# A change to a kernel

A Trainium2 kernel in Tile. Each change is traced through the code before it is run; then its result is given, and at the end why.

## The inputs

From the reference program:

~~~python
D_MODEL = 1024
BATCH = 1
SEQ = 1024
DEPTH = 1
CHUNK = 64
MIX_W = D_MODEL
FOX_W = MIX_W // 2
LRU_W = MIX_W - FOX_W
FOX_HEADS = 8
FOX_HD = FOX_W // FOX_HEADS
LRU_BLOCKS = 8
LRU_BW = LRU_W // LRU_BLOCKS
LRU_C = 8.0
CONV_K = 4
D_FF = 4 * D_MODEL
Q_BLOCK = 128
LN_EPS = 1e-5
DN_ALPHA = (2.0 * DEPTH) ** 0.25
DN_BETA = (8.0 * DEPTH) ** -0.25
Q_OFF = 0
K_OFF = Q_OFF + FOX_W
V_OFF = K_OFF + FOX_W
LX_OFF = V_OFF + FOX_W
LG_OFF = LX_OFF + LRU_W
FG_OFF = LG_OFF + LRU_W
IN_COLS = FG_OFF + FOX_HEADS
kernel_name = "fox_rglru_macaron_deepnorm_block"
_drawn_inputs = setup_inputs
def setup_inputs(seed: int = 0) -> dict:
    key = jax.random.key(seed)
    ks = iter(jax.random.split(key, 32))
    f32 = jnp.float32
    def nrm(shape, scale):
        return jax.random.normal(next(ks), shape, f32) * scale
    d_in, d_ff = D_MODEL ** -0.5, D_FF ** -0.5
    x = jax.random.normal(next(ks), (BATCH, SEQ, D_MODEL), f32)
    w_in = nrm((DEPTH, D_MODEL, IN_COLS), d_in)
    w_in = w_in.at[:, :, V_OFF:V_OFF + FOX_W].multiply(DN_BETA)
    a0 = jax.random.uniform(next(ks), (DEPTH, LRU_W), f32, 0.9, 0.999)
    p = a0 ** (1.0 / LRU_C)
    lru_lambda = jnp.log(p) - jnp.log1p(-p)
    return {
        "x": x,
        "ffn1_w_gate": nrm((DEPTH, D_MODEL, D_FF), d_in),
        "ffn1_w_up": nrm((DEPTH, D_MODEL, D_FF), d_in),
        "ffn1_w_down": nrm((DEPTH, D_FF, D_MODEL), d_ff * DN_BETA),
        "ln1_g": 1.0 + nrm((DEPTH, D_MODEL), 0.02),
        "ln1_b": nrm((DEPTH, D_MODEL), 0.02),
        "w_in": w_in,
        "b_forget": 3.0 + nrm((DEPTH, FOX_HEADS), 0.1),
        "conv_w": nrm((DEPTH, CONV_K, LRU_W), CONV_K ** -0.5),
        "conv_b": nrm((DEPTH, LRU_W), 0.02),
        "rg_wa": nrm((DEPTH, LRU_BLOCKS, LRU_BW, LRU_BW), LRU_BW ** -0.5),
        "rg_ba": nrm((DEPTH, LRU_BLOCKS, LRU_BW), 0.02),
        "rg_wx": nrm((DEPTH, LRU_BLOCKS, LRU_BW, LRU_BW), LRU_BW ** -0.5),
        "rg_bx": nrm((DEPTH, LRU_BLOCKS, LRU_BW), 0.02),
        "lru_lambda": lru_lambda,
        "w_out": nrm((DEPTH, MIX_W, D_MODEL), (MIX_W ** -0.5) * DN_BETA),
        "ln2_g": 1.0 + nrm((DEPTH, D_MODEL), 0.02),
        "ln2_b": nrm((DEPTH, D_MODEL), 0.02),
        "ffn2_w_gate": nrm((DEPTH, D_MODEL, D_FF), d_in),
        "ffn2_w_up": nrm((DEPTH, D_MODEL, D_FF), d_in),
        "ffn2_w_down": nrm((DEPTH, D_FF, D_MODEL), d_ff * DN_BETA),
        "ln3_g": 1.0 + nrm((DEPTH, D_MODEL), 0.02),
        "ln3_b": nrm((DEPTH, D_MODEL), 0.02),
    }
def setup_inputs(seed=0):
    import zlib
    import numpy as np
    out = dict(_drawn_inputs(seed))
    spreads = {}
    factors = {'ln1_g': 2.671,
     'b_forget': 64.0,
     'rg_ba': 30.05,
     'rg_bx': 28.697,
     'ln2_g': 2.831,
     'ln2_b': 2.847,
     'ln3_g': 7.538,
     'ln3_b': 7.769}
    for name, (base, spread) in spreads.items():
        noise = np.random.default_rng([zlib.crc32(name.encode()), seed]).standard_normal(out[name].shape)
        drawn = base * np.exp(spread * noise) if base else spread * noise
        out[name] = __import__('jax').numpy.asarray(drawn.astype(out[name].dtype))
    for name, factor in factors.items():
        out[name] = (out[name] * factor).astype(out[name].dtype)
    return out
~~~

## The kernel

This version passes the check below. Parts that the changes do not touch are left out, as marked.

~~~python
import math
from contextlib import ExitStack, contextmanager, nullcontext
import concourse.bass as bass
import concourse.tile as tile
from concourse import mybir
from concourse._compat import with_exitstack
from concourse.masks import make_identity
F32 = mybir.dt.float32
F32R = mybir.dt.float32r
I32 = mybir.dt.int32
AF = mybir.ActivationFunctionType
ALU = mybir.AluOpType
PSUM = bass.MemoryType.PSUM
DRAM = bass.MemoryType.DRAM
P = 128
D = 1024
T = 1024
FF = 4096
KT = D // P
NT = T // P
H = 512
FOX = 512
HEADS = 8
Q_OFF, K_OFF, V_OFF, LX_OFF, LG_OFF, FG_OFF = 0, 512, 1024, 1536, 2048, 2560
ALPHA = 2.0 ** 0.25
EPS = 1e-5
VW = 256 + 2 * HEADS
PRODUCTS = {
# ... lines 29 to 36 left out
GELU_C = math.sqrt(2.0 / math.pi)
LINE = 64
ENGINES = {mybir.EngineType.PE, mybir.EngineType.DVE, mybir.EngineType.Activation}
EDGE = 56
def f32(ap):
    return ap.bitcast(F32)
class Block:
    def __init__(self, ctx, tc):
# ... lines 45 to 47 left out
        def pool(name, bufs=1, **kw):
            return ctx.enter_context(tc.tile_pool(name=name, bufs=bufs, **kw))
        self.edge = pool("edge", side="right")
        self.edge.tile([P, EDGE], F32, name="edge")
        self.const = pool("const")
        self.rawp = pool("rawp", 2)
# ... lines 54 to 57 left out
        self.ident = self.const.tile([P, P], F32, name="ident")
        make_identity(nc, self.ident)
        self.eps = self.const.tile([P, 1], F32, name="eps")
        nc.vector.memset(self.eps, EPS)
    @contextmanager
    def pool(self, name, bufs=1, **kw):
        with self.tc.tile_pool(name=self.nm(name), bufs=bufs, reuse_waits="tile", **kw) as p:
            yield p
    @contextmanager
    def banks(self):
        with self.pool("bank", 6, space=PSUM) as ps, self.pool("sum", 2, space=PSUM) as xs:
            self.sum_bank = lambda: xs.tile([P, H], F32, tag="x", name=self.nm("x"))
            yield lambda: ps.tile([P, H], F32, tag="b", name=self.nm("b"))
    def issue_behind(self, later, earlier):
        self.tc.add_manual_dep(later.ins, earlier.ins.name, mybir.DependencyInfo(mybir.DependencyClass.NoSync, mybir.DependencyReason.DATA),
                               reason="issue_behind")
    def fetch(self, dst, src):
        if self.fetched is None:
            self.fetched = self.nc.sync.dma_start(dst, src)
        else:
            with self.tc.issue_after(self.fetched.ins):
                self.fetched = self.nc.sync.dma_start(dst, src)
    def row(self):
        return self.rowp.tile([P, D], F32, tag="row", name=self.nm("row"))
    def open_acc(self, src, half):
        if half == 0:
            self.acc = [self.row() for _ in range(NT)]
        for i in range(4 * half, 4 * half + 4):
            self.fetch(self.acc[i], src[i * P:(i + 1) * P, :])
            self.scale_acc(i)
    def scale_acc(self, i):
        self.nc.scalar.activation(self.acc[i], self.acc[i], AF.Copy, scale=ALPHA)
    @contextmanager
    def psum(self):
        with self.pool("psS", 2, space=PSUM) as self.psS, self.pool("psA", 4, space=PSUM) as self.psA:
            yield
    def nm(self, s):
        self.n += 1
        return f"{s}_{self.n}"
    def s_tile(self):
        return self.psS.tile([P, 2, H], F32, tag="s", name=self.nm("s"))
    def s_banks(self):
        s = self.s_tile()
        return iter([s[:, 0, :], s[:, 1, :]]).__next__
    def a_tile(self):
        return self.psA.tile([P, H], F32, tag="a", name=self.nm("a"))
    def raw(self, shape):
        return self.rawp.tile(shape, F32, tag="raw", name=self.nm("raw"))
    def split(self, src, shape, pool, tag):
        nc = self.nc
        hi = pool.tile(shape, F32R, tag=tag, name=self.nm("hi"))
        lo = pool.tile(shape, F32R, tag=tag, name=self.nm("lo"))
        nc.scalar.copy(hi, src)
        nc.vector.tensor_tensor(lo, src, f32(hi), ALU.subtract)
        return hi, lo
    def split_ws(self, src, k):
        hi, lo = (self.wsp.tile([P, 4 * VW], F32R, tag="ws", name=self.nm("w"))[:, 0:D].rearrange("p (k c) -> p k c", k=k) for _ in range(2))
        self.nc.scalar.copy(hi, src)
        self.nc.vector.tensor_tensor(lo, src, f32(hi), ALU.subtract)
        return hi, lo
    def mm3(self, out, lhs, rhs, first, last, goes_on=False):
        mm = self.nc.tensor.matmul
        (ah, al), (bh, bl) = lhs, rhs
        mm(out, ah, bh, start=first, stop=False, skip_group_check=goes_on)
        mm(out, ah, bl, start=False, stop=False, skip_group_check=goes_on)
        mm(out, al, bh, start=False, stop=last, skip_group_check=goes_on)
    def open_xT(self, pool, half):
        self.xT[half] = [[pool.tile([P, 4, H], F32R, tag=f"w{2 * n + l}", name=self.nm("xT")) for l in range(2)] for n in range(2)]
    def x_parts(self, half, k):
        return tuple(t[:, k % 4, :] for t in self.xT[half][k // 4])
    def to_xT(self, i, in_s):
        nc = self.nc
        cols = slice((i % 4) * P, (i % 4 + 1) * P)
        bank = self.s_banks() if in_s else self.a_tile
        for half in range(2):
            xh, xl = (t[:, :, cols] for t in self.xT[i // 4][half])
            pt = self.transposed(self.acc[i], half, bank)
            nc.scalar.copy(xh, pt)
            self.mark = nc.vector.tensor_tensor(xl, pt, f32(xh), ALU.subtract)
        self.scale_acc(i)
    def load_gb(self, g, b, gb):
        for t, v in zip(gb, (g, b)):
            self.fetch(t, bass.AP(tensor=v.tensor, offset=v.offset, ap=[[0, P], [1, D]]))
        self.nc.gpsimd.tensor_scalar(gb[0], gb[0], -1.0, 1.0, op0=ALU.mult, op1=ALU.mult)
        self.gb = gb
    def layer_norm(self, i, done=None):
        nc, v, gb = self.nc, self.nc.vector, self.gb
        a = self.acc[i]
        st = self.small.tile([P, 2, 6], F32, tag="st", name=self.nm("st"))
        for j in range(2):
            v.bn_stats(st[:, j, :], a[:, j * H:(j + 1) * H])
        s = self.small.tile([P, 8], F32, tag="ln", name=self.nm("ln"))
# ... lines 150 to 161 left out
    def project(self, out, w, half, wsl=slice(0, P)):
        for k in range(KT):
            self.mm3(out, (w[0][:, k, wsl], w[1][:, k, wsl]), self.x_parts(half, k), k == 0, k == KT - 1)
    def down_tile(self, i, f_tiles, scale, halves=(0, 1)):
        ts = slice(i * P, (i + 1) * P)
        for d in halves:
            ds = slice(d * H, (d + 1) * H)
            pa = self.a_tile()
            for n, (h, w) in enumerate(f_tiles):
                self.mm3(pa, tuple(v[:, ts] for v in h), tuple(v[:, ds] for v in w), n == 0, n == len(f_tiles) - 1)
            self.nc.vector.scalar_tensor_tensor(self.acc[i][:, ds], pa, scale, self.acc[i][:, ds], op0=ALU.mult, op1=ALU.add)
    def open_blocks(self, pool, names):
        for n in names:
            t = tuple(pool.tile([P, KT if n == "1" else 4, H], F32R, name=self.nm("A" + n)) for _ in range(2))
            if n == "1":
                self.A["11"] = tuple(v[:, 0:4, :] for v in t)
                self.A["12"] = tuple(v[:, 4:KT, :] for v in t)
            else:
                self.A[n] = t
    def transposed(self, rows, half, bank):
        pt = bank()
        for k in range(4):
            c = (4 * half + k) * P
            self.nc.tensor.transpose(pt[:, k * P:(k + 1) * P], rows[:, c:c + P], self.ident)
        return pt.rearrange("p (k t) -> p k t", t=P)
    def block_parts(self, name, j, src):
        hi, lo = (t[:, :, j * P:(j + 1) * P] for t in self.A[name])
        self.nc.scalar.copy(hi, src)
        self.nc.vector.tensor_tensor(lo, src, f32(hi), ALU.subtract)
    def block_1(self, j, half, rows, bank):
        self.block_parts(("11", "12")[half], j, self.transposed(rows, half, bank))
    def gu_views(self, *ws):
        return [w.rearrange("(k p) f -> p k f", p=P) for w in ws]
    def first_raws(self, *ws):
        raws = [self.raw([P, KT, 2 * P]) for _ in ws]
        def load(half):
            ks = slice(4 * half, 4 * half + 4)
            for r, w in zip(raws, self.gu_views(*ws)):
                self.nc.sync.dma_start(r[:, ks, :], w[:, ks, 0:2 * P])
        return raws, load
    def gate_up(self, wg, wu, h_d, rows, bank, tp, wsp, raws, later=None, aside=None, js=(0, 1, 2, 3)):
        nc, v = self.nc, self.nc.vector
        A = self.A
        def block(dt=F32):
            return wsp.tile([P, 4, P], dt, tag="ws", name=self.nm("ws"))
        def two_blocks():
            return block(F32R), block(F32R)
        def parts(src, to=None):
            hi, lo = to or two_blocks()
            nc.scalar.copy(hi, src)
            v.tensor_tensor(lo, src, f32(hi), ALU.subtract)
            return hi, lo
        def less(x, y):
            t = tp.tile([P, 4, P], F32, tag="t", name=self.nm("t"))
            v.tensor_tensor(t, x, y, ALU.subtract)
            return t
        def quarters(r):
            return r[:, 0:4, 0:P], r[:, 0:4, P:], r[:, 4:KT, 0:P], r[:, 4:KT, P:]
        def weights(pair, view, w):
            r = self.raw([P, KT, 2 * P])
            nc.sync.dma_start(r, view[:, :, pair * 2 * P:(pair + 1) * 2 * P])
            b11, b12, b21, b22 = quarters(r)
            w["11"] = parts(b11)
            w["21"] = parts(b21)
            t1 = less(b12, b11)
            t2 = less(b22, t1)
            w["t2"] = parts(t2)
            w["t1"] = parts(t1)
            w["t3"] = parts(less(b22, b12))
            w["22"] = parts(b22)
            w["t4"] = parts(less(b21, t2))
        def first_pair(g, u):
            both = g, u
            q = {m: quarters(r) for m, r in zip(both, raws)}
            r1, r2 = rows[0:4], rows[4:NT]
            late = []
            def put(to, src):
                hi, lo = to
                late.append((lo, src, hi))
                return nc.scalar.copy(hi, src)
            def do(n=1):
                for _ in range(n):
                    lo, src, hi = late.pop(0)
                    v.tensor_tensor(lo, src, f32(hi), ALU.subtract)
            def place(name, j):
                return tuple(x[:, :, j * P:(j + 1) * P] for x in A[name])
            def fill(m, n, src):
                m.w[n] = homes[n, m] if (n, m) in homes else two_blocks()
                return put(m.w[n], src)
            homes = {(n, m): two_blocks() for n in ("11", "21", "t1") for m in both}
            t21 = [block() for _ in range(4)]
            t1, t2, t4, t3 = {}, {}, {}, {}
            if later:
                for j in range(4):
                    put(place("11", j), self.transposed(r1[j], 0, bank))
                    do()
                put(place("12", 0), self.transposed(r1[0], 1, bank))
                fill(g, "11", q[g][0])
                do()
                for j in (1, 2):
                    put(place("12", j), self.transposed(r1[j], 1, bank))
                    do()
                fill(u, "11", q[u][0])
                do()
                put(place("12", 3), self.transposed(r1[3], 1, bank))
                do(2)
            else:
                for m in both:
                    fill(m, "11", q[m][0])
                do(2)
            g.sum, u.sum = self.sum_bank(), self.sum_bank()
            g.product("11", "11", g.sum, True)
            t1[g] = less(q[g][1], q[g][0])
            fill(g, "21", q[g][2])
            t1[u] = less(q[u][1], q[u][0])
            do()
            fill(u, "21", q[u][2])
            u.product("11", "11", u.sum, True)
            s = [block() for _ in range(4)]
            casts = [fill(g, "t1", t1[g])]
            do()
            if later:
                nc.scalar.copy(g.s1, g.sum)
            casts += [fill(u, "t1", t1[u])]
            do()
            t2[g] = less(q[g][3], t1[g])
            do()
            t2[u] = less(q[u][3], t1[u])
            a22, two = {}, {}
            def add_two(m):
                v.tensor_tensor(m.c[0], two[m], m.s1, ALU.add)
            def put_22(*js):
                for j in js:
                    put(place("22", j), a22[j])
            for n, j in enumerate(js):
                copy = nc.scalar.copy(t21[j], self.transposed(r2[j], 0, bank))
                a22[j] = self.transposed(r2[j], 1, bank)
                if n == 0 and later:
                    nc.scalar.copy(u.s1, u.sum)
                if n:
                    put(place("s1", js[n - 1]), s[js[n - 1]])
                if n == 1 and not later:
                    for m in both:
                        self.issue_behind(nc.scalar.copy(m.s1, m.sum), copy)
                v.tensor_tensor(s[j], a22[j], t21[j], ALU.add)
                if n:
                    do()
            put(place("s1", js[3]), s[js[3]])
            two[g] = g.product("21", "12")
            put_22(js[0])
            do(2)
            two[u] = u.product("21", "12")
            add_two(g)
            if later:
                later()
            put_22(*js[1:])
            g.z = g.product("t1", "s1")
            do(3)
            a11 = [self.transposed(r1[j], 0, bank) for j in range(2)]
            u.z = u.product("t1", "s1")
            add_two(u)
            a11 += [self.transposed(r1[j], 0, bank) for j in (2, 3)]
            for m in both:
                t4[m] = less(q[m][2], t2[m])
            fill(g, "t4", t4[g])
            fill(u, "t4", t4[u])
            do(2)
            nc.scalar.copy(g.s5, g.z)
            four = {g: g.product("t4", "22")}
            def s2(j):
                v.tensor_tensor(s[j], s[j], a11[j], ALU.subtract)
                put(place("s2", j), s[j])
            def s3(j):
                v.tensor_tensor(t21[j], a11[j], t21[j], ALU.subtract)
                put(place("s3", j), t21[j])
            s2(0)
            s3(0)
            s2(1)
            do(2)
            four[u] = u.product("t4", "22")
            nc.scalar.copy(u.s5, u.z)
            s2(2)
            do()
            s2(3)
            do()
            fill(g, "t2", t2[g])
            do()
            fill(u, "t2", t2[u])
            do()
            nc.scalar.copy(g.c[2], four[g])
            g.product("t2", "s2", g.sum)
            s3(1)
            do()
            u.product("t2", "s2", u.sum)
            nc.scalar.copy(u.c[2], four[u])
            s3(2)
            do()
            s3(3)
            do()
            for m in both:
                t3[m] = less(q[m][3], q[m][1])
            a12 = [self.transposed(r1[j], 1, bank) for j in range(4)]
            fill(g, "t3", t3[g])
            do()
            fill(u, "t3", t3[u])
            do()
            fill(g, "22", q[g][3])
            do()
            fill(u, "22", q[u][3])
            do(2)
            def s4(j):
                v.tensor_tensor(s[j], a12[j], s[j], ALU.subtract)
                put(place("s4", j), s[j])
            def add_seven(m):
                v.tensor_tensor(m.c[3], m.sum, m.s5, ALU.add)
                v.tensor_tensor(m.c[2], m.c[2], m.sum, ALU.add)
            nc.scalar.copy(g.u, g.sum)
            s4(0)
            nc.scalar.copy(u.u, u.sum)
            g.product("t3", "s3", g.sum)
            s4(1)
            do()
            for m in both:
                v.tensor_tensor(m.u, m.u, m.s5, ALU.add)
            s4(2)
            do()
            u.product("t3", "s3", u.sum)
            s4(3)
            do()
            add_seven(g)
            do()
            three = {m: m.product("22", "s4") for m in both}
            add_seven(u)
            for m in both:
                v.tensor_tensor(m.c[1], three[m], m.u, ALU.add)
        class Matrix:
            def __init__(m, rows, s1, u, s5):
                m.w, m.s1, m.u, m.s5 = {}, s1, u, s5
                m.c = [r[:, k * H:(k + 1) * H] for k in range(2) for r in rows]
            def product(m, n, a, x=None, new=False):
                if x is None:
                    x, new = bank(), True
                for k in range(4):
                    self.mm3(x, tuple(t[:, k, :] for t in m.w[n]), tuple(t[:, k, :] for t in A[a]), new and k == 0, k == 3, not new)
                return x
            def one(m):
                m.sum = self.sum_bank()
                m.product("11", "11", m.sum, True)
                nc.scalar.copy(m.s1, m.sum)
            def two(m):
                v.tensor_tensor(m.c[0], m.product("21", "12"), m.s1, ALU.add)
            def six(m):
                nc.scalar.copy(m.u, m.product("t2", "s2", m.sum))
            def five(m):
                m.z = m.product("t1", "s1")
                nc.scalar.copy(m.s5, m.z)
            def seven(m):
                v.tensor_tensor(m.c[3], m.product("t3", "s3", m.sum), m.s5, ALU.add)
            def three(m):
                v.tensor_tensor(m.c[1], m.product("22", "s4", m.z), m.u, ALU.add)
            def four(m):
                self.last_copy = nc.scalar.copy(m.c[2], m.product("t4", "22", m.sum))
        def silu(g):
            for t in g:
                nc.scalar.activation(t, t, AF.Silu)
        def halves(r):
            return r[:, 0:H], r[:, H:]
        pending = None
        for pair in range(FF // P // 2):
# ... lines 431 to 451 left out
            def end(pair=pair, finish=finish):
                store = finish()
                if aside is not None and pair == 2:
                    with self.tc.issue_after(store.ins):
                        aside()
            if pair == 0:
                with self.tc.manual_schedule(engines=ENGINES) if later else nullcontext():
                    first_pair(gate, up)
                silu((g0, g1))
# ... lines 461 to 464 left out
            for m in (gate, up):
# ... lines 466 to 470 left out
                def pending(m=m, gate=gate, g=(g0, g1), end=end, last=pair == FF // P // 2 - 1):
                    m.four()
                    if m is gate:
                        silu(g)
                    elif not last:
                        end()
        pending()
        return finish
    def down_ffn(self, wd, h_d, ln, order, vp, wp, finish, src, hooks, tail, homes, after=None):
# ... lines 480 to 482 left out
        with self.pool("dn_gb") as gp, self.pool("dn_b") as bp, self.pool("dn_t", 2) as tp:
# ... lines 484 to 486 left out
            def load(slot):
                if slot >= NQ * len(order):
                    return
                n, q = divmod(slot, NQ)
                idx, (b, c, _), _ = PRODUCTS[order[n]]
                raws[slot] = self.raw([P, 4, H])
                self.fetch(raws[slot], h_d[q][idx].rearrange("f p t -> p f t"))
                for name in (b, c):
                    if name and (name, q) not in blocks:
                        t = blocks[name, q] = places[name].tile([P, 4, H], F32, tag=f"w{q}", name=self.nm("wd"))
                        j = int(name[1]) - 1
                        self.fetch(t, wd_v[int(name[0]) - 1][:, 4 * q:4 * q + 4, j * H:(j + 1) * H])
            def parts(src, home, first):
                if home:
                    t = places[home[0]].tile([P, 4, H], F32R, tag=home[1], name=self.nm("ws"))
                    hi, lo = t[:, 0:2, :], t[:, 2:4, :]
                else:
                    hi, lo = (self.wsp.tile([P, 4 * VW], F32R, tag="ws", name=self.nm("ws"))[:, 0:2 * H]
                              .rearrange("p (k c) -> p k c", k=2) for _ in range(2))
                cast = nc.scalar.copy(hi, src)
                if first:
                    self.issue_behind(self.last_copy, cast)
                self.mark = v.tensor_tensor(lo, src, f32(hi), ALU.subtract)
                return [(hi[:, k, :], lo[:, k, :]) for k in range(2)]
            def operands(n, f):
                q, j = divmod(f, 4)
                k = (f - 4 * NQ + tail) // 2 if n == last else -1
                home = homes[k] if 0 <= k < len(homes) else (None, None)
                b, c, op = ("12", None, None) if n == last and order[n] == 6 else PRODUCTS[order[n]][1]
                x = parts(raws[NQ * n + q][:, j:j + 2, :], home[0], n == f == 0)
                y = blocks[b, q][:, j:j + 2, :]
                if c:
                    t = tp.tile([P, 2, H], F32, tag="t", name=self.nm("t"))
                    v.tensor_tensor(t, y, blocks[c, q][:, j:j + 2, :], op)
                    y = t
                return list(zip(x, parts(y, home[1], n == f == 0)))
            def product(n, f, t, x, y):
                self.mm3(banks[n][t], tuple(p[:, t * P:(t + 1) * P] for p in x), y, f == 0, f == 4 * NQ - 1)
            def add(n, t, m, j, sign):
                a = self.acc[4 * m + t][:, j * H:(j + 1) * H]
                v.scalar_tensor_tensor(a, banks[n][t], 0.5 * sign, a, op0=ALU.mult, op1=ALU.add)
            def adds(n, t):
                return [lambda c=c: add(n, t, *c) for c in PRODUCTS[order[n]][2]]
            def norm(i):
                self.layer_norm(i)
            def rest():
                with self.tc.issue_after(self.mark.ins):
                    finish()
            def open_gb():
                self.load_gb(*ln, [gp.tile([P, D], F32, name=self.nm("gb")) for _ in range(2)])
# ... lines 537 to 541 left out
                def sum_6(q):
                    t = blocks["12", q]
                    v.tensor_tensor(t, blocks["11", q], t, ALU.add)
# ... lines 545 to 550 left out
            for n in range(len(order)):
# ... lines 552 to 557 left out
                for f in range(4 * NQ):
                    if f % 2 == 0:
                        two = operands(n, f)
                    held.append((f, *two[f % 2]))
                    if n < last or f < 4 * NQ - tail:
                        for t in range(4):
                            product(n, f, t, *held[-1][1:])
# ... lines 565 to 569 left out
            for t in range(4):
                for f, x, y in held:
                    product(last, f, t, x, y)
                for g in adds(last, t):
                    g()
                if after and t == 3:
                    self.layer_norm(4 + t, after)
                else:
# ... lines 578 to 582 left out
    def log1p_exp_neg_abs(self, pool, x, shape):
        nc = self.nc
        e, z, z2, s = (pool.tile(shape, F32, name=self.nm("lp")) for _ in range(4))
# ... lines 586 to 597 left out
    def mixer_consts(self, conv_w, conv_b, wa, ba, wx, bx, lam, b_forget, w_in):
        nc, c = self.nc, self.const
        self.cw = c.tile([P, 4, 4], F32, name="cw")
        for k in range(4):
            nc.gpsimd.dma_start(self.cw[:, :, k], conv_w[k].rearrange("(c p) -> p c", p=P))
        vecs, four = [], c.tile([P, 4, 4], F32, name="vecs")
# ... lines 604 to 610 left out
        self.sp2 = c.tile([P, 4], F32, name="sp2")
        self.spm4 = c.tile([P, 4], F32, name="spm4")
# ... lines 613 to 618 left out
        self.gate_raw = c.tile([P, 2, P], F32, name="gate_raw")
        nc.gpsimd.memset(self.gate_raw, 0.0)
        self.bf = c.tile([P, HEADS], F32, name="bf")
        nc.gpsimd.dma_start(self.bf, bass.AP(tensor=b_forget.tensor, offset=b_forget.offset, ap=[[0, P], [1, HEADS]]))
        wr = c.tile([P, KT, HEADS], F32, name="wfr")
        nc.gpsimd.dma_start(wr, w_in.rearrange("(k p) f -> p k f", p=P)[:, :, FG_OFF:FG_OFF + HEADS])
        self.fgz = c.tile([P, HEADS, NT], F32, name="fgz")
        self.wf = wr
        self.tri = c.tile([P, P], F32, name="tri")
        self.ones = c.tile([P, P], F32, name="ones")
        nc.gpsimd.memset(self.ones, 1.0)
        nc.gpsimd.affine_select(self.tri, self.ones, pattern=[[1, P]], compare_op=ALU.is_ge, fill=0.0, base=0, channel_multiplier=-1)
    def gate_w(self, c, tp):
        raw = self.gate_raw
        for n, src in enumerate(self.gate_src):
            for b in range(2):
                self.nc.gpsimd.dma_start(raw[b * 64:(b + 1) * 64, n, b * 64:(b + 1) * 64], src[b, c])
        return self.split(raw, [P, 2, P], tp, "gw")
    def lru(self, c, half, s, tp, mix, state, between):
        nc, v = self.nc, self.nc.vector
        def tmp(tag, shape=(P, H), dt=F32):
            return tp.tile(list(shape), dt, tag=tag, name=self.nm(tag))
        zx = tp.tile([P, H + LINE], F32, tag="zx", name=self.nm("zx"))[:, 0:H + 3]
        if half == 0:
            v.memset(zx[:, 0:3], 0.0)
        else:
            v.tensor_copy(zx[:, 0:3], state["z"])
        nc.scalar.copy(zx[:, 3:], s[:, 0, :])
        if half == 0:
            state["z"] = self.small.tile([P, 3], F32, tag="zc", name=self.nm("zc"))
# ... lines 649 to 653 left out
        uh, ul = tmp("ua", dt=F32R), tmp("ue", dt=F32R)
        nc.scalar.copy(uh, u)
        v.tensor_tensor(ul, u, f32(uh), ALU.subtract)
        g = tmp("g")
# ... lines 658 to 682 left out
        if half == 0:
            state["h"] = self.small.tile([P, 1], F32, tag="hc", name=self.nm("hc"))
            v.tensor_copy(state["h"], e[:, H - 1:H])
        v.scalar_tensor_tensor(g, g, -0.5, e, op0=ALU.mult, op1=ALU.mult)
        hs = slice(half * H, (half + 1) * H)
        nc.scalar.copy(mix[0][:, hs], g)
        v.tensor_tensor(mix[1][:, hs], g, f32(mix[0][:, hs]), ALU.subtract)
    def forget(self):
# ... lines 691 to 707 left out
        self.cum_d = self.dram.tile([HEADS, T], F32, name="cum_d")
        nc.sync.dma_start(self.cum_d.rearrange("h (i t) -> (h i) t", t=P), ct)
    def columns(self, w_in, *offs):
        r = self.raw([P, 2, KT, P])
        for n, off in enumerate(offs):
            self.nc.sync.dma_start(r[:, n], w_in.rearrange("(k p) f -> p k f", p=P)[:, :, off:off + P])
        return [self.split_ws(r[:, n], KT) for n in range(2)]
    def mixer_in(self, w_in, lw, qw, later):
        nc = self.nc
        wv = w_in.rearrange("(k p) f -> p k f", p=P)
        self.q_d, self.k_d = (self.dram.tile([HEADS // 2, 2, P, T], F32, name=f"{n}_d") for n in "qk")
        self.v_d = self.dram.tile([HEADS, T, P], F32, name="v_d")
        self.mix_lru = []
        with self.tc.tile_pool(name="lru_t", bufs=1, reuse_waits="tile") as tp, \
                self.tc.tile_pool(name="lru_g", bufs=4, reuse_waits="tile") as gp, \
                self.tc.tile_pool(name="ev", bufs=3, reuse_waits="tile") as ev:
            def lru_half(c, half):
                s = self.s_tile()
                self.project(s[:, 0, :], lw[0], half)
                self.project(s[:, 1, :], lw[1], half)
                for g in later[:2]:
                    g()
                self.lru(c, half, s, tp, mix, state, lambda: qk_half(c, half))
            def qk_half(c, half):
                s = self.s_tile()
                hs = slice(half * H, (half + 1) * H)
                for n in range(2):
                    self.project(s[:, n, :], qw[n], half)
                for g in later[2:]:
                    g()
                later.clear()
                for n, (scale, dst) in enumerate(zip((-0.125, 1.0), (self.q_d, self.k_d))):
                    hl = [ev.tile([P, H], F32R, tag="ev", name=self.nm("ev")) for _ in range(2)]
# ... lines 741 to 744 left out
            def v_tile(i):
# ... lines 746 to 759 left out
                hl = (tp if free else ev).tile([P, 4, 2, 64], F32R, tag=free or "ev", name=self.nm("evv"))
                pv = pa[:, 0:256].rearrange("p (h d) -> p h d", h=4)
                for par in range(2):
                    hi, lo = hl[:, par::2, par, :], hl[:, par::2, 1 - par, :]
                    both = (nc.scalar.copy(hi, pv[:, par::2, :]),
                            nc.vector.tensor_tensor(lo, pv[:, par::2, :], f32(hi), ALU.subtract))
                    if i == NT - 3:
# ... lines 767 to 769 left out
            for c in range(4):
                mix = tuple(self.hp.tile([P, T], F32R, tag="h", name=self.nm("mix")) for _ in range(2))
# ... lines 772 to 788 left out
                for g in range(2):
                    ks = slice(4 * g, 4 * g + 4)
                    hi, lo = (self.wsp.tile([P, 4, VW], F32R, tag="ws", name=self.nm("wv")) for _ in range(2))
                    nc.scalar.copy(hi[:, :, 0:256], r[:, ks, :])
                    nc.vector.tensor_tensor(lo[:, :, 0:256], r[:, ks, :], f32(hi[:, :, 0:256]), ALU.subtract)
                    if cc == 0:
                        f = hi[:, :, 256:VW]
                        nc.scalar.copy(f[:, :, 0:HEADS], self.wf[:, ks, :])
                        nc.vector.tensor_tensor(f[:, :, HEADS:], self.wf[:, ks, :], f32(f[:, :, 0:HEADS]), ALU.subtract)
                    vw.append((hi, lo))
                for i in range(NT):
                    v_tile(i)
                if cc == 0:
                    self.forget()
    def out_w(self, w_out, row0):
        wv = w_out.rearrange("(f p) d -> p f d", p=P)
        for c in range(2):
            r = self.raw([P, 2, D])
            f0 = row0 // P + 2 * c
            self.nc.sync.dma_start(r, wv[:, f0:f0 + 2, :])
            for j in range(2):
                yield tuple(t[:, 0, :] for t in self.split_ws(r[:, j:j + 1, :], 1))
    def attention(self, w_out, mixp, ln, normed):
        nc, v = self.nc, self.nc.vector
        mm = nc.tensor.matmul
        lru_w, (last_hi, last_lo) = self.out_w(w_out, FOX), self.marks
        lru_tiles = list(zip(self.mix_lru[0:2], lru_w))
        with self.tc.issue_after(last_hi.ins), self.tc.issue_after(last_lo.ins):
            lru_tiles += list(zip(self.mix_lru[2:4], lru_w))
        with self.pool("att_p", 3) as pp, self.pool("att_t", 1) as tp, self.pool("att_pt", 6) as ptp, self.pool("att_qk", 2, side="right") as qkp:
            def load(h):
                vt = qkp.tile([P, NT, P], F32R, tag="v", name=self.nm("v"))
                cum = qkp.tile([P, T], F32, tag="cum", name=self.nm("cum"))
                q, kh, kl = (qkp.tile([P, T], F32R, tag=t, name=self.nm(t)) for t in ("q", "kh", "kl"))
                mine = slice(64 * (h % 2), 64 * (h % 2) + 64)
                for j in range(2):
                    rows = slice(64 * j, 64 * j + 64)
                    nc.sync.dma_start(f32(q[rows]), self.q_d[h // 2, j, mine, :])
                    nc.sync.dma_start(f32(kh[rows]), self.k_d[h // 2, 0, mine, :])
                    nc.sync.dma_start(f32(kl[rows]), self.k_d[h // 2, 1, mine, :])
                row = self.cum_d[h:h + 1, :]
                nc.sync.dma_start(cum, bass.AP(tensor=row.tensor, offset=row.offset, ap=[[0, P], [1, T]]))
                self.last_load = nc.sync.dma_start(f32(vt), self.v_d[h].rearrange("(j p) d -> p j d", p=P))
                return q, kh, kl, vt, cum
            sums, inv = self.fgz, self.wf.rearrange("p h i -> p (h i)").rearrange("p (h i) -> p h i", h=HEADS)
            def probs(h, i):
                q, kh, kl, _, cum = heads[h]
                n = (i + 1) * P
                ts = slice(i * P, n)
                s = self.s_tile()
                for bank in range((n + H - 1) // H):
                    c1 = min(max(n - bank * H, 256), H)
                    cols = slice(bank * H, bank * H + c1)
                    mm(s[:, bank, 0:c1], q[:, ts], kh[:, cols], start=True, stop=False)
                    scores = mm(s[:, bank, 0:c1], q[:, ts], kl[:, cols], start=False, stop=True)
                sf = s.rearrange("p b c -> p (b c)")
                p = pp.tile([P, T], F32, tag="p", name=self.nm("p"))
                nc.gpsimd.affine_select(cum[:, ts], cum[:, ts], pattern=[[-1, P]], compare_op=ALU.is_ge, fill=1e30, base=0, channel_multiplier=1)
                m = self.small.tile([P, 4], F32, tag="m", name=self.nm("m"))
                v.tensor_tensor_reduce(p[:, 0:n], sf[:, 0:n], cum[:, 0:n], 1.0, 3e38, ALU.add, ALU.min, m[:, 1:2])
                nc.scalar.activation(p[:, 0:n], p[:, 0:n], AF.Exp, bias=m[:, 1:2], scale=-1.0, accum_out=sums[:, h, i:i + 1])
                if h < LAST:
                    v.reciprocal(m[:, 3:4], sums[:, h, i:i + 1])
                    nc.gpsimd.tensor_scalar(p[:, 0:n], p[:, 0:n], m[:, 3:4], 1.0, op0=ALU.mult, op1=ALU.mult)
                return p, scores
            def to_pT(h, i, p):
                if i % 2:
                    pts[h, i // 2] = [tuple(ptp.tile([P, 4, 256], F32R, tag="pt", name=self.nm("pt")) for _ in range(2))
                                      for _ in range((i + 4) // 4)]
                for g in range((i + 4) // 4):
                    js = range(4 * g, min(4 * g + 4, i + 1))
                    pa = self.a_tile()
                    for j in js:
                        nc.tensor.transpose(pa[:, (j % 4) * P:(j % 4 + 1) * P], p[:, j * P:(j + 1) * P], self.ident)
                    w = len(js)
                    pav = pa.rearrange("p (j t) -> p j t", j=4)[:, 0:w, :]
                    hi, lo = (x[:, 0:w, (i % 2) * P:(i % 2 + 1) * P] for x in pts[h, i // 2][g])
                    nc.scalar.copy(hi, pav)
                    v.tensor_tensor(lo, pav, f32(hi), ALU.subtract)
                if h > LAST and h % 2 and i % 2 == 0:
                    r = inv[:, h - 1:h + 1, i:i + 2]
                    v.reciprocal(r, sums[:, h - 1:h + 1, i:i + 2])
                    nc.gpsimd.tensor_copy(self.gate_raw.rearrange("p u (b d) -> p u b d", b=2),
                                          r.rearrange("p b u -> p u b").unsqueeze(3).to_broadcast([P, 2, 2, 64]))
            def values(h, qt):
                vt = heads[h][3]
                b = h % 2
                rows, rest = slice(64 * b, 64 * b + 64), slice(64 - 64 * b, P - 64 * b)
                pv = self.a_tile()
                last = 2 * qt + 1
                for j in range(last + 1):
                    ps = slice(P, 256) if j == last else slice(0, 256)
                    for l in range(2):
                        mm(pv[:, ps], vt[:, j, :], pts[h, qt][j // 4][l][:, j % 4, ps], start=j == 0 and l == 0, stop=j == last and l == 1)
                cols = slice(qt * 256, (qt + 1) * 256)
                t = outs[h // 2]
                nc.scalar.copy(t[rows, cols], pv[rest, 0:256])
                v.tensor_tensor(t[rows, cols], t[rows, cols], pv[rows, 0:256], ALU.add)
                if b:
                    if h > LAST:
                        pr = self.a_tile()
                        for u in range(2):
                            nc.tensor.transpose(pr[:, u * P:(u + 1) * P], self.gate_raw[:, u], self.ident)
                        v.tensor_tensor(t[:, cols], t[:, cols], pr[:, 0:256], ALU.mult)
                    hi, lo = (x[:, cols] for x in mixes[h // 2])
                    nc.scalar.copy(hi, t[:, cols])
                    (nc.gpsimd if LAST < h < HEADS - 1 else v).tensor_tensor(lo, t[:, cols], f32(hi), ALU.subtract)
                    if qt == 0 and h < HEADS - 1:
                        for l in range(2):
                            nc.gpsimd.dma_start(mix_d[h // 2][l], f32(mixes[h // 2][l]))
            heads, pts, ps, outs, mixes = {}, {}, {}, {}, {}
            mix_d = [self.dram.tile([2, P, T], F32, name=f"mix{c}_d") for c in range(3)]
            units = [(h, i) for h in range(HEADS - 2) for i in reversed(range(NT))]
            units += [(6 + h, i) for h, i in ((0, 7), (0, 6), (0, 5), (0, 4), (1, 7), (1, 6), (0, 3), (0, 2),
                                              (1, 5), (1, 4), (0, 1), (0, 0), (1, 3), (1, 2), (1, 1), (1, 0))]
            tiles, mix, w_fox, w_steps = [], [], [], self.out_w(w_out, 0)
            MIXES = 40, 50, 52
            fill = [(i, d) for i in range(NT) for d in range(2)]
            AHEAD, LAST = 3, 4
            def due(n):
                return [u for u in (n - AHEAD, n - AHEAD + 1) if 0 <= u < len(units) and u + AHEAD - (u >= LAST * NT) == n]
            heads[0] = load(0)
            def out_tile():
                i, d = tiles.pop(0)
                self.down_tile(i, list(zip(mix + [mixes[3]], w_fox)), 1.0, (d,))
                if d:
                    self.layer_norm(i)
                    normed(i)
            for n in range(len(units) + AHEAD + 1):
                if n < len(units):
                    h, i = units[n]
                    if i == 5 and h < 6 or (h, i) == (6, 6):
                        heads[h + 1] = load(h + 1)
                    if i == NT - 1:
                        if h % 2 == 0:
                            outs[h // 2] = tp.tile([P, T], F32, tag="o", name=self.nm("o"))
                        else:
                            mixes[h // 2] = tuple(mixp.tile([P, T], F32R, tag="h", name=self.nm("mix")) for _ in range(2))
                    ps[n], scores = probs(h, i)
                for m in due(n):
                    to_pT(*units[m], ps.pop(m))
                for m in due(n - 1):
                    h, i = units[m]
                    if i % 2 == 0:
                        values(h, i // 2)
                        if h == HEADS - 1:
                            tiles += [(i + 1, 0), (i + 1, 1), (i, 0), (i, 1)]
                if fill and (n < 2 or n % 8 in (2, 3, 4)):
                    i, d = fill.pop(0)
                    with self.tc.issue_after(scores.ins) if n < 3 else nullcontext():
                        self.down_tile(i, lru_tiles, 1.0, (d,))
                if 45 <= n < 53 and n % 2:
                    w_fox.append(next(w_steps))
                if n in MIXES:
                    mix.append(tuple(self.hp.tile([P, T], F32R, tag="h", name=self.nm("mix")) for _ in range(2)))
                    for l in range(2):
                        nc.sync.dma_start(f32(mix[-1][l]), mix_d[len(mix) - 1][l])
                    if len(mix) == 3:
                        self.load_gb(*ln, [self.hp.tile([P, T], F32, tag="h", name=self.nm("gb")) for _ in range(2)])
                if tiles:
                    out_tile()
            return tiles, out_tile
@with_exitstack
def kernel_body(
    ctx: ExitStack,
    tc: tile.TileContext,
    x, ffn1_w_gate, ffn1_w_up, ffn1_w_down, ln1_g, ln1_b, w_in, b_forget, conv_w, conv_b,
    rg_wa, rg_ba, rg_wx, rg_bx, lru_lambda, w_out, ln2_g, ln2_b,
    ffn2_w_gate, ffn2_w_up, ffn2_w_down, ln3_g, ln3_b,
    out,
):
    nc = tc.nc
    blk = Block(ctx, tc)
    xf = x[0]
    h_d = [[blk.dram.tile([7, 4, P, H], F32, name=f"h{n}{q}_d") for q in range(4)] for n in range(2)]
    x2_d = blk.dram.tile([T, D], F32, name="x2_d")
    REST = ("s1", "s2", "s4", "s3")
    with blk.pool("xl", side="right") as xl, blk.pool("x1") as x1, blk.pool("gu_t", 4) as tp, blk.pool("x22") as x22, \
            blk.pool("gu_ws", 16) as wsp, blk.banks() as bank, ExitStack() as inner:
        blk.open_blocks(x1, ("1",))
        blk.open_blocks(x22, ("22",))
        blk.open_blocks(xl, ("s3", "s1", "s2"))
        rows = [blk.row() for _ in range(4)]
        x2 = inner.enter_context(ExitStack())
        xp = x2.enter_context(blk.pool("x2", 4, side="right"))
        rows += [xp.tile([P, D], F32, tag="x2", name=blk.nm("x2")) for _ in range(4)]
        def open_s4():
            x2.close()
            blk.open_blocks(inner.enter_context(blk.pool("s4", side="right")), ("s4",))
        raws, load = blk.first_raws(ffn1_w_gate[0], ffn1_w_up[0])
        warm = bank()
        for _ in range(12):
            nc.tensor.transpose(warm[:, 0:P], blk.ident, blk.ident)
        for i in range(NT):
            if i == 4:
                load(0)
                load(1)
            nc.sync.dma_start(rows[i], xf[i * P:(i + 1) * P, :])
        finish = blk.gate_up(ffn1_w_gate[0], ffn1_w_up[0], h_d[0], rows, bank, tp, wsp, raws, open_s4, lambda: blk.mixer_consts(
            conv_w[0], conv_b[0], rg_wa[0], rg_ba[0], rg_wx[0], rg_bx[0], lru_lambda[0], b_forget[0], w_in[0]))
    with blk.psum():
        left = ExitStack()
        blk.wsp = left.enter_context(blk.pool("mx_ws", 8))
        with blk.pool("dn_v", side="right") as vp, blk.pool("dn_w", side="right") as wp:
            first = []
            def hooks(norm):
                def xT(i, in_s):
                    return lambda: blk.to_xT(i, in_s)
                def columns(*offs):
                    return lambda: first.append(blk.columns(w_in[0], *offs))
                n = [lambda i=i: norm(i) for i in range(4)]
                return {
                    (5, 0): [lambda: blk.open_xT(vp, 0)], (5, 7): [n[0]], (5, 11): [n[1], xT(0, False)], (5, 15): [xT(1, False)],
                    (6, 3): [n[2]], (6, 7): [n[3], xT(2, True)], (6, 11): [xT(3, True)], (6, 13): [columns(LX_OFF, LG_OFF)], (7, 2): [columns(Q_OFF, K_OFF)],
                }
            blk.down_ffn(ffn1_w_down[0], h_d[0], (ln1_g[0], ln1_b[0]), (5, 1, 4, 7, 3, 6, 2), vp, wp, finish, xf, hooks, 6,
                         [(("21", f"w{k}"), ("21", f"w{k + 1}")) for k in (0, 2)])
            blk.open_xT(wp, 1)
            blk.hp = left.enter_context(blk.pool("mx", 8))
            blk.mixer_in(w_in[0], *first, [lambda i=i: blk.to_xT(i, False) for i in range(4, NT)])
        mp = left.enter_context(blk.pool("mxp", 2))
        blk.fetched = None
        tiles, out_tile = blk.attention(w_out[0], mp, (ln2_g[0], ln2_b[0]),
                      lambda i: nc.gpsimd.dma_start(x2_d[(i + 4) % NT * P:((i + 4) % NT + 1) * P, :], blk.acc[i]))
        rows = blk.acc[4:] + blk.acc[:4]
        right = ExitStack()
        xr = right.enter_context(blk.pool("xr", side="right"))
        wsp = right.enter_context(blk.pool("gu_ws", 16, side="right"))
        blk.open_blocks(xr, ("22", "1"))
        for j in range(4):
            bank = blk.s_banks()
            for half in range(2):
                blk.block_1(j, half, rows[j], bank)
            if tiles:
                out_tile()
        while tiles:
            out_tile()
        left.close()
    with blk.pool("xl") as xl, blk.pool("gu_t", 4) as tp, blk.banks() as bank:
        blk.open_blocks(xl, REST)
        raws, load = blk.first_raws(ffn2_w_gate[0], ffn2_w_up[0])
        with tc.issue_after(blk.last_load.ins):
            load(0)
            load(1)
        finish = blk.gate_up(ffn2_w_gate[0], ffn2_w_up[0], h_d[1], rows, bank, tp, wsp, raws, js=(3, 2, 1, 0))
    right.close()
    with blk.psum(), blk.pool("dn_ws", 10) as blk.wsp, blk.pool("dn_v", side="right") as vp, blk.pool("dn_w", side="right") as wp:
        def store(i, ds=slice(0, D)):
            t = (i + 4) % NT
            nc.sync.dma_start(out[0, t * P:(t + 1) * P, ds], blk.acc[i][:, ds])
        def hooks(norm):
            n = [lambda i=i: (norm(i), store(i)) for i in range(4)]
            return {(5, 7): [n[0]], (5, 13): [n[1]], (6, 15): n[2:]}
# ... lines 1042 to 1044 left out
_INS = ['x', 'ffn1_w_gate', 'ffn1_w_up', 'ffn1_w_down', 'ln1_g', 'ln1_b', 'w_in', 'b_forget', 'conv_w', 'conv_b',
        'rg_wa', 'rg_ba', 'rg_wx', 'rg_bx', 'lru_lambda', 'w_out', 'ln2_g', 'ln2_b',
        'ffn2_w_gate', 'ffn2_w_up', 'ffn2_w_down', 'ln3_g', 'ln3_b']
_OUTS = [((1, T, D), 'float32')]
def kernel(**inputs):
# ... lines 1050 to 1056 left out
    for name in _INS:
        a = _np.ascontiguousarray(inputs[name])
        arrays[f"in_{name}_dram"] = a
        args.append(nc.dram_tensor(f"in_{name}_dram", a.shape, _mybir.dt.from_np(a.dtype), kind="ExternalInput").ap())
    for i, (shape, dtype) in enumerate(_OUTS):
        dt = _mybir.dt.from_np(_np.dtype(dtype))
        args.append(nc.dram_tensor(f"out_{i}_dram", shape, dt, kind="ExternalOutput").ap())
# ... lines 1064 to 1068 left out
~~~

## The check

Each version is built for the chip and then run in the instruction-level simulator with its race detector on. The run must end, and the outputs must be finite and agree with the reference within bounds. A version can fail by a data race, a semaphore race, a deadlock, NaN or inf, wrong values, a read of memory that it has not written, or a refusal by the build. The simulator fills memory that was never written with NaN and refuses most reads of bytes that still belong to an earlier tile. Tile gives a tile its slot at its first write; tiles of one tag take their slots in the order in which the code first writes them, while other ready work may be reordered; a deadlock over slots is found when the kernel is built. The race detector takes semaphore waits and drains, with what follows from them, as order. Queue order serves between TensorE's matmuls and transposes, except in the row-tile case below; on another engine it does not order a compute instruction's write after an earlier compute instruction's read, whatever the distance. It also counts as data races, when nothing orders them, two engines on one PSUM bank and 32-partition quadrant, reads included; two matmuls from different row tiles of one tiling mode into one bank and quadrant; and two Pool instructions in which different Q7 cores both read or both write the same 16 partitions, the cores being counted from each operand's start partition. A wait on an engine's compute instruction covers its earlier compute instructions. Most reads of SBUF or PSUM bytes last written under another tensor's name are refused, padding included.

## Change 1, to the kernel above

~~~diff
--- before.py
+++ after.py
@@ -295,6 +295,9 @@
                     put(place("22", j), a22[j])
             for n, j in enumerate(js):
                 copy = nc.scalar.copy(t21[j], self.transposed(r2[j], 0, bank))
+                if n == 1 and not later:
+                    for cast in casts:
+                        self.issue_behind(cast, copy)
                 a22[j] = self.transposed(r2[j], 1, bank)
                 if n == 0 and later:
                     nc.scalar.copy(u.s1, u.sum)
@@ -302,7 +305,7 @@
                     put(place("s1", js[n - 1]), s[js[n - 1]])
                 if n == 1 and not later:
                     for m in both:
-                        self.issue_behind(nc.scalar.copy(m.s1, m.sum), copy)
+                        nc.scalar.copy(m.s1, m.sum)
                 v.tensor_tensor(s[j], a22[j], t21[j], ALU.add)
                 if n:
                     do()
~~~

### Trace

1. Hunk one: inside `for n, j in enumerate(js)`, at `n == 1 and not later`, both entries of `casts` get `self.issue_behind(cast, copy)`. The casts are scalar copies into the hi tiles of `homes["t1", g]` and `homes["t1", u]`. `copy` writes `t21[js[1]]`. All of these tiles are tag "ws" of `wsp`. Hunk two: the copies `nc.scalar.copy(m.s1, m.sum)` keep their place but lose their edge behind `copy`. No shape, PSUM bank or index changes.

2. Which call is affected? The first `gate_up` passes `open_s4` as `later`, so `not later` is false and nothing changes there. The second call gives no `later` and `js=(3, 2, 1, 0)`, so at n = 1, j = 2 and `copy` writes `t21[2]`. The names hold: `fill` returns `put(...)`, which returns the scalar copy, so `casts` holds two instructions in either branch.

3. Direction of the edge. `issue_behind(self, later, earlier)` calls `add_manual_dep(later.ins, earlier.ins.name, ...)`. In the old line the first argument was the s1 copy, traced after `copy`, and it was to issue after it. Now the first argument is `cast`, so the cast must issue after `copy`, although it is traced before it. Is a backward edge refused in itself? `self.issue_behind(self.last_copy, cast)` in `down_ffn` also holds an earlier-traced copy behind a later-traced cast, so the form alone is usable. What matters is whether `copy` needs the casts.

4. Data needs of `copy`. It reads a bank from `self.transposed(r2[2], 0, bank)`. Without `later` no bank of the six was taken before the loop. n = 0 takes two (t21 and a22), and n = 1 takes the third. The transposes read `rows` and `self.ident`. No byte of this comes from `t1`, so data and banks form no cycle.

5. Slot needs of `copy`. The pool is `blk.pool("gu_ws", 16, side="right")`, and `block()` always uses tag "ws". First writes in code order for this call:
 - `fill(g,"11")`, `fill(u,"11")` and `do(2)`: four tiles, 1 to 4.
 - `fill(g,"21")` hi is 5, its lo by `do()` is 6, `fill(u,"21")` hi is 7.
 - `casts = [fill(g,"t1",...)]` hi is 8, then `do()` writes u's "21" lo, 9.
 - `fill(u,"t1",...)` hi is 10, and the following two `do()` write the t1 lo tiles, 11 and 12.
 - n = 0: `t21[3]` is 13, `s[3]` is 14.
 - n = 1: `t21[2]` is 15, then `s[2]` is 16.

 The sixteen slots suffice without a release, so capacity is not the trouble.

6. Order over the tag. Tiles of one tag are first written in the code's order, and each gets its slot at its first write. The cast for g is the first write of tile 8, and the cast for u of tile 10. `copy` is the first write of tile 15, so it may not be placed before tiles 8 and 10 have been written. The new edge says that tile 8's write is placed only after `copy`. Tile 8 waits for tile 15, and tile 15 waits for tile 8.

7. Could another writer open tile 8 first? Its only writer before this is `put`'s `nc.scalar.copy(hi, src)`; the lo subtraction reads hi and writes another tile. Could the other edge direction rescue it? The old use, an s1 copy behind `copy`, fixes the meaning as later behind earlier, so no. The backward edge in `down_ffn` escapes because `last_copy` writes `m.c[2]`, outside the tag that its `cast` opens.

8. Remaining place, hunk two. The s1 copies still read `m.sum` after the matmuls of `product("11", "11", ...)`, and `add_two` reads `m.s1` later; Tile tracks these accesses. The edge was NoSync and supplied only issue order, so dropping it loses no protection. The lines that allot `s1` are left out, but its writer and reader are unchanged.

9. Weighing: hunk two is harmless. Hunk one puts the first write of "ws" tiles 8 and 10 behind the first write of tile 15 of the same tag. This holds on any schedule and comes up during the build, before any value or race could matter. The forecast is a deadlock over slots, found when the kernel is built.

Verdict before the run: it deadlocks (chance of passing: 6 in 100).

### Result

The version deadlocked.

~~~text
DeadlockException: Deadlock detected!
Tile raw_2167_12475 (needed by I-12476, InstDMACopy from kernel.py::222) is waiting for a slot of tag 'raw' of pool 'rawp' (bufs=2); all of that tag's slots are held by raw_2082_12027, raw_2083_12028.
Tile b_2123_12148 (needed by I-12149, InstMatmult from kernel.py::185) is waiting for a slot of tag 'b' of pool 'bank_2072' (bufs=6); all of that tag's slots are held by b_2117_12106, b_2118_12112, b_2119_12118, b_2120_12124, b_2121_12134, b_2122_12140.
Tile t_2133_12246 (needed by I-12247, InstTensorTensor from kernel.py::216) is waiting for a slot of tag 't' of pool 'gu_t_2071' (bufs=4); all of that tag's slots are held by t_2109_12074, t_2110_12077, t_2115_12101, t_2116_12104.
If the tiles on a line above must be live at the same time, raise bufs= for their tag or give some of them another tag.
  line 1067, in kernel: with _tile.TileContext(nc) as tc:
~~~

## Trying a fix

Step 6 found it. Its blocked "ws" order leaves b_2117 to b_2122 unread, so b_2123 has no bank, and holds t_2109 and t_2110 (`t1`), so t_2133 (`t4[g]`) has no slot. The casts must be written after `copy` in the code too.

~~~diff
--- before.py
+++ after.py
@@ -279,12 +279,14 @@
             u.product("11", "11", u.sum, True)
             s = [block() for _ in range(4)]
-            casts = [fill(g, "t1", t1[g])]
+            if later:
+                fill(g, "t1", t1[g])
             do()
             if later:
                 nc.scalar.copy(g.s1, g.sum)
-            casts += [fill(u, "t1", t1[u])]
-            do()
+                fill(u, "t1", t1[u])
+                do()
             t2[g] = less(q[g][3], t1[g])
-            do()
+            if later:
+                do()
             t2[u] = less(q[u][3], t1[u])
             a22, two = {}, {}
@@ -297,6 +299,7 @@
                 copy = nc.scalar.copy(t21[j], self.transposed(r2[j], 0, bank))
                 if n == 1 and not later:
-                    for cast in casts:
-                        self.issue_behind(cast, copy)
+                    for m in both:
+                        self.issue_behind(fill(m, "t1", t1[m]), copy)
+                    do(2)
                 a22[j] = self.transposed(r2[j], 1, bank)
                 if n == 0 and later:
~~~

The edges now point forward: `copy` opens "ws" tile 11, the casts 12 and 13, their low parts 14 and 15, and `s[2]` tile 16. Tile 17, `t21[1]`, needs a release from the "11" products, as before. `late` is empty at n = 1, so `do(2)` takes exactly the two t1 pairs, and the first call keeps its order. The remaining risk is the freed s1 copies, whose destinations are in left-out lines; their accesses are tracked, so a pass is likely. Chance of passing: 88 in 100.

The patched version passed the check.

The run confirms that the cycle is gone and that the freed s1 copies pass; the patched version was not run on a chip. The patch cures the fault and keeps both hunks. It gives up placing the t1 casts before `copy` in tag order, so the order over "ws" now implies the kept edge. "The casts must be written after `copy`" holds only while that edge is kept. The s1 risk that the try named rested on left-out lines.

## Why change 1 failed

The rule that decides the case is the checker's: tiles of one tag are first written in the order of the code. An edge that puts the first write of an earlier "ws" tile behind that of a later one contradicts it, however many slots are free. Before the change the t1 casts stood ahead of `copy` in the code, and the manual edge in this loop held only the s1 copies, traced after it.

On a chip. The build stops while the instructions are being ordered, so no program exists and nothing reaches a chip.

The trace in hindsight. The forecast was right. Steps 5 and 6 decided it: the count of first writes holds, and so does the cycle built on it. Step 8 called dropping the s1 edge harmless, and the patched version passed without that edge. The message fits the cycle but lists only the starved tags, not "ws".

To carry over. When a manual issue edge holds an instruction behind one traced later, check whether both make the first write of tiles of the same tag: code order over that tag then closes a cycle, even with slots enough for both.
